# A change to a kernel

A Trainium2 kernel in Tile for eight cores. Each change is traced through the code before it is run; then its result is given, and at the end why.

## The inputs

From the reference program:

~~~python
D_MODEL = 1024
BATCH = 1
SEQ = 1024
DEPTH = 1
GRID_W = 64
CTX_LEN = 256
N_FOURIER_GROUPS = 4
FOURIER_GROUP_W = 128
FOURIER_W = N_FOURIER_GROUPS * FOURIER_GROUP_W
N_HEADS = 8
QK_NOPE = 64
QK_ROPE = 32
HEAD_QK = QK_NOPE + QK_ROPE
V_DIM = 64
Q_LORA = 256
KV_LORA = 128
MLA_W = N_HEADS * V_DIM
N_BRANCH = 2
D_FF = 4 * D_MODEL
D_IN = FOURIER_W + Q_LORA + KV_LORA + QK_ROPE + N_BRANCH * D_MODEL
ROPE_THETA = 10000.0
Q_BLOCK = 128
EPS = 1e-6
kernel_name = "hybrid_fourier_mla_dit_block"
_drawn_inputs = setup_float32
def setup_float32(seed: int = 0) -> dict:
    key = jax.random.key(0)
    ks = jax.random.split(key, 24)
    D, L = D_MODEL, DEPTH
    def w(k, shape, fan_in, mult=1.0):
        return jax.random.normal(k, shape, jnp.float32) * (mult * fan_in ** -0.5)
    def gain(k, shape):
        return 1.0 + 0.05 * jax.random.normal(k, shape, jnp.float32)
    return {
        "x": jax.random.normal(ks[0], (BATCH, SEQ, D), jnp.float32),
        "c": jax.random.normal(ks[1], (BATCH, D), jnp.float32),
        "ctx": jax.random.normal(ks[2], (BATCH, CTX_LEN, D), jnp.float32),
        "c_ctx": jax.random.normal(ks[3], (D,), jnp.float32),
        "ada_w": w(ks[4], (L, D, 6 * D), D, 0.5),
        "ada_b": 0.02 * jax.random.normal(ks[5], (L, 6 * D), jnp.float32),
        "norm1_g": gain(ks[6], (L, D)),
        "norm2_g": gain(ks[7], (L, D)),
        "w_in": w(ks[8], (L, D, D_IN), D),
        "b_gate": 0.02 * jax.random.normal(ks[9], (L, N_BRANCH * D), jnp.float32),
        "w_fourier": w(ks[10], (L, FOURIER_W, D), FOURIER_W),
        "q_norm_g": gain(ks[11], (L, Q_LORA)),
        "w_qb": w(ks[12], (L, Q_LORA, N_HEADS * HEAD_QK), Q_LORA),
        "kv_norm_g": gain(ks[13], (L, KV_LORA)),
        "w_kvb": w(ks[14], (L, KV_LORA, N_HEADS * (QK_NOPE + V_DIM)), KV_LORA),
        "q_gain": gain(ks[15], (L, HEAD_QK)),
        "k_gain": gain(ks[16], (L, HEAD_QK)),
        "w_mla_o": w(ks[17], (L, MLA_W, D), MLA_W),
        "w_out": w(ks[18], (L, D, D), D),
        "w_up": w(ks[19], (L, D, D_FF), D),
        "w_down": w(ks[20], (L, D_FF, D), D_FF),
    }
def setup_float32(seed=0):
    import zlib
    import numpy as np
    out = dict(_drawn_inputs(seed))
    spreads = {}
    factors = {'ctx': 8.0,
     'c_ctx': 6.662,
     'norm1_g': 7.972,
     'b_gate': 23.109,
     'q_norm_g': 8.0,
     'w_qb': 3.945,
     'kv_norm_g': 8.0,
     'q_gain': 8.0,
     'k_gain': 8.0,
     'norm2_g': 4.965}
    for name, (base, spread) in spreads.items():
        noise = np.random.default_rng([zlib.crc32(name.encode()), seed]).standard_normal(out[name].shape)
        drawn = base * np.exp(spread * noise) if base else spread * noise
        out[name] = __import__('jax').numpy.asarray(drawn.astype(out[name].dtype))
    for name, factor in factors.items():
        out[name] = (out[name] * factor).astype(out[name].dtype)
    return out
def setup_inputs():
    return {k: jnp.asarray(v).astype(jnp.bfloat16) for k, v in setup_float32(0).items()}
~~~

## The kernel

This version passes the check below. Parts that the changes do not touch are left out, as marked.

~~~python
import numpy as np
import ml_dtypes
import concourse.bass as bass
from concourse import mybir
BF = mybir.dt.bfloat16
F32 = mybir.dt.float32
F16 = mybir.dt.float16
ACTF = mybir.ActivationFunctionType
ALU = mybir.AluOpType
AX = mybir.AxisListType
CORES = ("core_a", "core_b", "hbm")
KB = 1024
def input_shard_spec():
    return {
        "x": (None, CORES, None),
        "ctx": (None, CORES, None),
        "c": (None, CORES),
        "c_ctx": (CORES,),
        "ada_w": (None, CORES, None),
        "w_qb": (None, None, CORES),
        "w_kvb": (None, None, CORES),
        "w_up": (None, None, CORES),
    }
def rope_tables():
    n = np.arange(1024)
    row, col = (n // 64).astype(np.float32), (n % 64).astype(np.float32)
    freqs = (10000.0 ** (-np.arange(8, dtype=np.float32) / 8)).astype(np.float32)
    ar, ac = row[:, None] * freqs[None], col[:, None] * freqs[None]
    ang = np.concatenate([ar, ar, ac, ac], axis=-1)
    return np.cos(ang).astype(np.float32), np.sin(ang).astype(np.float32)
def constants():
    cos, sin = rope_tables()
# ... lines 33 to 37 left out
    for i in range(32):
        if i < 16:
            xr[64 + i] = cos[rows, i]
            xr[96 + i] = sin[rows, i] * sgn[i]
        else:
            yc[64 + i] = cos[cols, i]
            yc[96 + i] = sin[cols, i] * sgn[i]
# ... lines 45 to 49 left out
    for p in range(8):
        for e in range(2):
            k = slice(128 * p + e, 128 * p + 128, 2)
            cs[p, :, 128 * e : 128 * e + 64] = cn[:512, k]
            cs[p, :, 128 * e + 64 : 128 * e + 128] = sn[:512, k]
# ... lines 55 to 64 left out
    cbh = np.concatenate([ident.astype(np.float16).view(np.uint16), cb.astype(ml_dtypes.bfloat16).view(np.uint16)], axis=1)
    return ktab, qtab, cs.astype(np.float16), cbh.view(ml_dtypes.bfloat16), ch.astype(np.float16)
def kernel(tc, ins, outs):
    nc = tc.nc
    ET = mybir.EngineType
    with tc.manual_schedule(engines={ET.PE, ET.Activation, ET.DVE}):
        _block(tc, nc, ins, outs)
def _block(tc, nc, ins, outs):
    G = [list(range(8))]
# ... lines 74 to 79 left out
    PE, ACT, DVE, POOL, SP = nc.tensor, nc.scalar, nc.vector, nc.gpsimd, nc.sync
    SYNC = mybir.DependencyInfo(mybir.DependencyClass.Sync, mybir.DependencyReason.DATA)
    MUL, ADD, SUB, MAX, MIN = ALU.mult, ALU.add, ALU.subtract, ALU.max, ALU.min
# ... lines 83 to 87 left out
    ):
        def at(shape, dt, name, kb):
            return arena.tile(shape, dt, name=name, offset=int(kb * KB))
        def ps(name, tag, dt=F32):
            bufs = {"s": 3, "t": 2, "f": 2, "v": 1}[tag]
            return psp.tile([128, 512 if dt == F32 else 1024], dt, name=name, tag=tag, bufs=bufs)
        w_g = [at([128, 8, 512], BF, f"w_g{i}", kb) for i, kb in enumerate([0, 8, 16, 80])]
        rsa = at([128, 1024], F32, "rsa", 24)
        g2r = at([128, 1024], F32, "g2r", 28)
# ... lines 97 to 110 left out
        junk1 = at([128, 1024], BF, "junk1", 100)
        snf = at([128, 512], F16, "snf", 102)
        CS = at([128, 4, 256], F16, "CS", 104)
        sd = [[at([128, 4, 256], F16, f"sd{h}{e}", 92 + 4 * h + 2 * e) for e in range(2)] for h in range(2)]
        ZT = at([128, 4, 256], F16, "ZT", 108)
        snk = at([128, 320], F16, "snk", 110)
# ... lines 117 to 122 left out
        U = [at([128, 512], F16, f"U{i}", 122 + i) for i in range(2)]
# ... lines 124 to 144 left out
        xk = at([128, 2560], BF, "xk", 167)
        gf = xf[:].bitcast(F16).rearrange("p (r f) -> p r f", r=8)
        gq = xq[:].bitcast(F16).rearrange("p (r f) -> p r f", r=8)
        gk = xk[:].bitcast(F16).rearrange("p (r f) -> p r f", r=8)
# ... lines 149 to 152 left out
        mp1a = shp.tile([128, 8, 32], F32, name="mp1a")
        mp2a = shp.tile([128, 8, 32], F32, name="mp2a")
        hla = shp.tile([64, 8, 128], BF, name="hla")
        gatt = shp.tile([128, 8, 64], F16, name="gatt")
        cbh = mp.tile([128, 384], BF, name="cbh")
        chh = mp.tile([128, 352], F16, name="chh")
        idh, ident, sel = cbh[:, 0:128].bitcast(F16), cbh[:, 128:256], cbh[:, 256:384]
        C128, nS128, comb = chh[:, 0:128], chh[:, 128:256], chh[:, 256:352]
        nident_t = mp.tile([128, 128], BF, name="nident")
        ones_t = mp.tile([128, 128], BF, name="ones")
        nident, ones = nident_t[:], ones_t[:]
        csil = mp.tile([128, 2], BF, name="csil")
        vecA = mp.tile([56, 128], BF, name="vecA")
        vecs = mp.tile([97, 128], BF, name="vecs")
        qtab = mp.tile([128, 80], F32, name="qtab")
        ktab = mp.tile([128, 64], F32, name="ktab")
        wq = mp.tile([128, 2, 128], BF, name="wq")
        wkv = mp.tile([128, 128], BF, name="wkv")
        loads = []
        def wload(out, in_, depth=3):
            d = SP.dma_start(out=out, in_=in_)
            if len(loads) >= depth:
                tc.add_manual_dep(d.ins, loads[-depth].ins.name, SYNC, reason="prefetch depth")
            loads.append(d)
            return d
        def rows(src):
            return src.rearrange("(r f) -> r f", f=128)
        def kpn(src):
            return src.rearrange("(k p) n -> p k n", p=128)
        SP.dma_start(out=csil[:, 0:1], in_=ins["c"][0].unsqueeze(1))
        ACT.dma_start(out=csil[:, 1:2], in_=ins["c_ctx"][:].unsqueeze(1))
        ACT.preload_act_table_set("natural_log_exp_and_others")
        wload(x_sb[:], ins["x"][0], depth=9)
        for i in range(2):
            wload(ada1[:, 1024 * i : 1024 * i + 1024], ins["ada_w"][0][:, 1024 * i : 1024 * i + 1024], depth=9)
        wload(ctx_sb[:], ins["ctx"][0], depth=9)
        SP.dma_start(out=cbh[:], in_=cbh_d[:, :])
        pid = SP.partition_id()
        eps = mp.tile([128, 4], F32, name="eps")
        bc32 = mp.tile([64, 128], BF, name="bc32")
# ... lines 193 to 199 left out
        ss1 = mp.tile([128, 2], F32, name="ss1")
        ss2 = mp.tile([128, 3], F32, name="ss2")
        st = mp.tile([128, 224], F16, name="st")
        sc = mp.tile([32, 224], F16, name="sc")
        kT = mp.tile([97, 1280], F16, name="kT")
        qT = mp.tile([97, 1024], F16, name="qT")
        V = mp.tile([128, 10, 65], BF, name="V")
# ... lines 207 to 217 left out
        ) as cc:
            sem = list(cc.sems)
            def gather(dst, src, s, pat="R p f -> S p R f"):
                inc = cc.remote_dma_broadcast_einops(dst, src, remote_sem=sem[s], repeat=pat)
                cc.wait_inc(sem[s], inc, acquire=[dst])
            POOL.dma_start(out=vecA[0:48, :], in_=rows(ins["ada_b"][0]))
            POOL.dma_start(out=vecA[48:56, :], in_=rows(ins["norm1_g"][0]))
            POOL.dma_start(out=vecs[83:84, 0:96], in_=ins["k_gain"][0:1, :])
            POOL.dma_start(out=vecs[82:83, :], in_=rows(ins["kv_norm_g"][0]))
            POOL.dma_start(out=vecs[80:82, :], in_=rows(ins["q_norm_g"][0]))
            POOL.dma_start(out=vecs[96:97, 0:96], in_=ins["q_gain"][0:1, :])
            POOL.dma_start(out=vecs[64:80, :], in_=rows(ins["b_gate"][0]))
            POOL.dma_start(out=vecs[0:8, :], in_=rows(ins["norm2_g"][0]))
            win = kpn(ins["w_in"][0])
            def load_qkv(i):
                return wload(w_qkv[:, 2 * i : 2 * i + 2, :], win[:, 2 * i : 2 * i + 2, 512:928], depth=9)
            for i in range(2):
                load_qkv(i)
            wu_d, wd_d = kpn(ins["w_up"][0]), kpn(ins["w_down"][0])
            ce = mp.tile([128, 2], F32, name="ce")
            csl = mp.tile([128, 2], F16, name="csl")
            ACT.activation(out=ce[:], in_=csil[:], func=ACTF.Exp, scale=-1.0)
            DVE.tensor_scalar(out=ce[:], in0=ce[:], scalar1=1.0, scalar2=None, op0=ADD)
            DVE.reciprocal(out=ce[:], in_=ce[:])
            DVE.tensor_tensor(out=csl[:], in0=ce[:], in1=csil[:], op=MUL)
            def warm_pe(n):
                warm = ps("warm", "s")
                for _ in range(n):
                    PE.matmul(warm[:], lhsT=x_sb[:, 0:128], rhs=x_sb[:, 0:512], start=True, stop=True)
            warm_pe(2)
            mps1 = ps("mps1", "f")
            for j in range(16):
                PE.matmul(mps1[:, 2 * j : 2 * j + 2], lhsT=ada1[:, 128 * j : 128 * j + 128], rhs=csl[:], start=True, stop=True)
            mp1 = mp.tile([128, 32], F32, name="mp1")
            mp1_w = DVE.tensor_copy(out=mp1[:], in_=mps1[:, 0:32])
            gather(mp1a[:], mp1[:], 0)
            def late_load(out, in_):
                d = POOL.dma_start(out=out, in_=in_)
                tc.add_manual_dep(d.ins, mp1_w.ins.name, SYNC, reason="gather first")
            for i in range(2, 4):
                d = load_qkv(i)
                tc.add_manual_dep(d.ins, mp1_w.ins.name, SYNC, reason="gather first")
            late_load(out=wkv[:], in_=ins["w_kvb"][0])
            late_load(out=wq[:, :, 0:96], in_=kpn(ins["w_qb"][0]))
            late_load(out=qtab[:], in_=qtab_d[:, :])
            late_load(out=chh[:], in_=chh_d[:, :])
            POOL.tensor_scalar(out=nident, in0=ident, scalar1=-1.0, scalar2=None, op0=MUL)
            for i in range(4):
                d = wload(w_f[:, 2 * i : 2 * i + 2, :], win[:, 2 * i : 2 * i + 2, 0:512])
                if i == 0:
                    tc.add_manual_dep(d.ins, mp1_w.ins.name, SYNC, reason="gather first")
            SP.dma_start(out=ktab[:], in_=ktab_d[bass.ds(pid * 128, 128), :])
            def load_g(c, i):
                return wload(w_g[c][:, 2 * i : 2 * i + 2, :], win[:, 2 * i : 2 * i + 2, 928 + 512 * c : 1440 + 512 * c], depth=4 if c > 1 else 3)
            for i in range(1):
                load_g(0, i)
            ssc = mp.tile([32, 1], F32, name="ssc")
            def rstd(out, bias, **kw):
                ACT.activation(out=out, in_=out, func=ACTF.Ln, bias=bias)
                ACT.activation(out=out, in_=out, func=ACTF.Exp, scale=-0.5)
            ACT.activation(out=junk1[:], in_=x_sb[:], func=ACTF.Square, scale=1.0 / 32.0, accum_out=ss1[:, 0:1])
            rstd(ss1[:, 0:1], eps[:, 0:1])
            ACT.activation(out=junk1[0:32, :], in_=ctx_sb[:], func=ACTF.Square, scale=1.0 / 32.0, accum_out=ssc[:])
            rstd(ssc[:], eps[0:32, 0:1])
            DVE.tensor_scalar(out=xn[:], in0=x_sb[:], scalar1=ss1[:, 0:1], scalar2=None, op0=MUL)
            ACT.activation(out=ctxn[:], in_=ctx_sb[:], func=ACTF.Copy, scale=ssc[:, 0:1])
            warm_pe(2)
            vTA = mp.tile([128, 56], F32, name="vTA")
            vpa = ps("vpa", "v", BF)
            PE.transpose(vpa[:, 0:56], vecA[:], ident[0:56, 0:56])
            DVE.tensor_copy(out=vTA[:], in_=vpa[:, 0:56])
            tps = [ps(f"tp_xn{i}", "t", F16) for i in range(2)]
            for k in range(8):
                PE.transpose(tps[k % 2][:, 128 * (k // 2) : 128 * (k // 2) + 128], xn[:, 128 * k : 128 * k + 128], idh)
            warm_pe(2)
            md1 = mp.tile([128, 32], F32, name="md1")
            DVE.tensor_reduce(out=md1[:], in_=mp1a[:].rearrange("p r j -> p j r"), axis=AX.X, op=ADD)
            m1v = md1[:].rearrange("p (j v) -> p j v", v=2)
            b1 = mp.tile([128, 8, 2], F32, name="b1")
            a1 = mp.tile([128, 8, 2], F32, name="a1")
            DVE.tensor_tensor(out=a1[:], in0=m1v[:, 8:16, :], in1=vTA[:, 8:16].unsqueeze(2).broadcast_to([128, 8, 2]), op=ADD)
            DVE.scalar_tensor_tensor(out=a1[:], in0=a1[:], scalar=1.0, in1=vTA[:, 48:56].unsqueeze(2).broadcast_to([128, 8, 2]), op0=ADD, op1=MUL)
            DVE.tensor_tensor(out=b1[:], in0=m1v[:, 0:8, :], in1=vTA[:, 0:8].unsqueeze(2).broadcast_to([128, 8, 2]), op=ADD)
            for k in range(8):
                src, dst = tps[k % 2][:, 128 * (k // 2) : 128 * (k // 2) + 128], hTs[k % 2][:, k // 2, :]
                if k % 2 == 0:
                    DVE.tensor_scalar(out=dst, in0=src, scalar1=a1[:, k, 0:1], scalar2=b1[:, k, 0:1], op0=MUL, op1=ADD)
                else:
                    ACT.activation(out=dst, in_=src, func=ACTF.Identity, scale=a1[:, k, 0:1], bias=b1[:, k, 0:1])
            tpcs = [ps(f"tp_cn{i}", "s", F16) for i in range(2)]
            pq = ps("pq", "s")
            def pq_mm(k):
                PE.matmul(pq[:, 0:416], lhsT=hTs[k % 2][:, k // 2, :], rhs=w_qkv[:, k, :], start=(k == 0), stop=(k == 7))
            for k in range(8):
                PE.transpose(tpcs[k % 2][:, 32 * (k // 2) : 32 * (k // 2) + 32], ctxn[:, 128 * k : 128 * k + 128], idh[0:32, 0:32])
            kgp = ps("kgp", "f")
            PE.matmul(kgp[:, 0:32], lhsT=sel[0:97, :], rhs=vecs[:, 64:96], start=True, stop=True)
            for k in range(8):
                pq_mm(k)
            for k in range(8):
                src, dst = tpcs[k % 2][:, 32 * (k // 2) : 32 * (k // 2) + 32], hcs[k % 2][:, k // 2, :]
                if k % 2 == 0:
                    DVE.tensor_scalar(out=dst, in0=src, scalar1=a1[:, k, 1:2], scalar2=b1[:, k, 1:2], op0=MUL, op1=ADD)
                else:
                    ACT.activation(out=dst, in_=src, func=ACTF.Identity, scale=a1[:, k, 1:2], bias=b1[:, k, 1:2])
            kgb = mp.tile([128, 64], F32, name="kgb")
            ktg = mp.tile([128, 64], F32, name="ktg")
# ... lines 325 to 335 left out
            vT = mp.tile([128, 97], F32, name="vT")
# ... lines 337 to 342 left out
            junk = mp.tile([128, 256], BF, name="junk")
# ... lines 344 to 348 left out
            krt = mp.tile([128, 2, 2, 8], F32, name="krt")
            kro = mp.tile([128, 32], F32, name="kro")
# ... lines 351 to 355 left out
            DVE.tensor_copy(out=st[:, 128:160], in_=pq[:, 384:416])
            DVE.tensor_tensor(out=st[:, 192:224], in0=kro[:], in1=krt[:].rearrange("p a h e -> p (a h e)"), op=ADD)
            DVE.tensor_copy(out=sc[:, 128:160], in_=pc[0:32, 128:160])
            DVE.tensor_tensor(out=sc[:, 192:224], in0=pc[0:32, 128:160], in1=kgb[0:32, 0:32], op=MUL)
            DVE.tensor_scalar(out=st[:, 0:128], in0=pq[:, 256:384], scalar1=ss2[:, 1:2], scalar2=None, op0=MUL)
            DVE.tensor_scalar(out=sc[:, 0:128], in0=pc[0:32, 0:128], scalar1=ss2[0:32, 2:3], scalar2=None, op0=MUL)
            warm_pe(4)
            qln = mp.tile([128, 256], F16, name="qln")
            ACT.activation(out=qln[:], in_=pq[:, 0:256], func=ACTF.Copy, scale=ss2[:, 0:1])
            tk = ps("tk", "t", F16)
            PE.transpose(tk[0:96, 160:288], st[:, 128:224], idh)
            PE.transpose(tk[0:96, 288:320], sc[:, 128:224], idh[0:32, 0:32])
            PE.transpose(tk[:, 0:128], st[:, 0:128], idh)
            PE.transpose(tk[:, 128:160], sc[:, 0:128], idh[0:32, 0:32])
            ACT.copy(out=snk[0:96, 160:320], in_=tk[0:96, 160:320])
            snk_w = DVE.tensor_scalar(out=snk[:, 0:160], in0=tk[:, 0:160], scalar1=vT[:, 82:83], scalar2=None, op0=MUL)
            gather(gk, snk[:], 1)
            tq = ps("tq", "v", F16)
            for k in range(2):
                PE.transpose(tq[:, 128 * k : 128 * k + 128], qln[:, 128 * k : 128 * k + 128], idh)
            for k in range(2):
                snq_w = DVE.tensor_scalar(out=snq[:, 128 * k : 128 * k + 128], in0=tq[:, 128 * k : 128 * k + 128], scalar1=vT[:, 80 + k : 81 + k], scalar2=None, op0=MUL)
            gather(gq, snq[:], 2)
            for kk in range(2):
                src = wq[:, kk, 64:96].rearrange(kv4, a=2, h=2)
                dst = wq[:, kk, 96:128].rearrange(kv4, a=2, h=2)
                DVE.tensor_copy(out=dst[:, :, 0, :], in_=src[:, :, 1, :])
                DVE.tensor_copy(out=dst[:, :, 1, :], in_=src[:, :, 0, :])
            DVE.tensor_tensor(out=vT[0:64, 96:97], in0=vT[0:64, 96:97], in1=vT[0:64, 83:84], op=MUL)
            qx = mp.tile([128, 16], F32, name="qx")
            qx_w = DVE.tensor_scalar(out=qx[:], in0=qtab[:, 0:16], scalar1=vT[:, 96:97], scalar2=1.0 / 16.0, op0=MUL, op1=MUL)
            for n in range(1, 8):
                d = load_g(n // 4, n % 4)
                if n < 5:
                    tc.add_manual_dep(d.ins, (qx_w if n > 1 else snk_w).ins.name, SYNC, reason="gather first")
            cs_v = cs_d[bass.ds(pid, 1)].rearrange("o (r p) f -> p (o r) f", p=128)
            wload(CS[:], cs_v, depth=4)
            for i in range(4):
                load_g(2, i)
            wf_d, wm_d, wo_d = kpn(ins["w_fourier"][0]), kpn(ins["w_mla_o"][0]), kpn(ins["w_out"][0])
            for i in range(4):
                wload(w_fo[:, i : i + 1, :], wf_d[:, i : i + 1, :], depth=4)
            for i in range(4):
                wload(ada2[:, 1024 * i : 1024 * i + 1024], ins["ada_w"][0][:, 2048 + 1024 * i : 3072 + 1024 * i], depth=4)
            for i in range(4):
                load_g(3, i)
            for i in range(4):
                wload(w_mo[:, i : i + 1, :], wm_d[:, i : i + 1, :], depth=4)
            for i in range(8):
                wload(w_out[:, i : i + 1, :], wo_d[:, i : i + 1, :], depth=4)
            pf = ps("pf", "f")
            for k in range(8):
                PE.matmul(pf[:, 0:512], lhsT=hTs[k % 2][:, k // 2, :], rhs=w_f[:, k, :], start=(k == 0), stop=(k == 7))
            ACT.copy(out=snf[:], in_=pf[:, 0:512])
            gather(gf, snf[:], 3)
            xT = mp.tile([128, 8, 128], BF, name="xT")
            tpx = ps("tp_x", "f", BF)
            for k in range(8):
                PE.transpose(tpx[:, 128 * k : 128 * k + 128], x_sb[:, 128 * k : 128 * k + 128], ident)
            warm_pe(1)
            nb = mp.tile([128, 16], F32, name="nb")
            gates = mp.tile([128, 16, 128], BF, name="gates")
            DVE.tensor_scalar(out=nb[:], in0=vT[:, 64:80], scalar1=-1.0, scalar2=None, op0=MUL)
            def gate_units(c, pg, o):
                def unit(j):
                    for k in range(8):
                        PE.matmul(
                            pg[:, o + 128 * j : o + 128 * j + 128],
                            lhsT=w_g[c][:, k, 128 * j : 128 * j + 128],
                            rhs=hTs[k % 2][:, k // 2, :],
                            start=(k == 0),
                            stop=(k == 7),
                        )
                return [lambda j=j: unit(j) for j in range(4)]
            def gate_copy(c, pg, o):
                DVE.tensor_copy(out=gt[c][:], in_=pg[:, o : o + 512].rearrange("p (j t) -> p j t", j=4))
            def gate_exp(c, js, src):
                for j in js:
                    ACT.activation(out=gt[c][:, j, :], in_=src(j), func=ACTF.Exp, scale=-1.0, bias=nb[:, 4 * c + j : 4 * c + j + 1])
            def gate_add(c):
                DVE.tensor_scalar(out=gt[c][:], in0=gt[c][:], scalar1=1e18, scalar2=1.0, op0=MIN, op1=ADD)
            def gate_ln(c):
                ACT.activation(out=gt[c][:], in_=gt[c][:], func=ACTF.Ln)
            def gate_sg(c):
                ACT.activation(out=gates[:, 4 * c : 4 * c + 4, :], in_=gt[c][:], func=ACTF.Exp, scale=-1.0)
            POOL.tensor_tensor(
                out=table[:],
                in0=qx[:].unsqueeze(2).broadcast_to([128, 16, 64]),
                in1=qtab[:, 16:80].unsqueeze(1).broadcast_to([128, 16, 64]),
                op=MUL,
            )
            tabf = table[:].rearrange("p a b -> p (a b)")
            kvc = mp.tile([128, 256], F16, name="kvc")
            def k_views(ch):
                if ch < 2:
                    r0 = 4 * ch
                    return 512, 4, gk[:, r0 : r0 + 4, 0:128], gk[64:96, r0 : r0 + 4, 160:288], gk[0:32, r0 : r0 + 4, 160:288]
                return 256, 8, gk[:, :, 128:160], gk[64:96, :, 288:320], gk[0:32, :, 288:320]
            kw, ks = [], []
            sqs = sqT + [mp.tile([128, 256], BF, name="sqT2")]
            lnk = lnT + [v1[0]]
            rsk = rsT + [v1[1]]
            sqq = [mp.tile([128, 512], BF, name="sqq0"), sqT[0]]
            def k_mm(ch):
                n, r, kvv, krr, krw = k_views(ch)
                w = ps(f"kw{ch}", "s")
                kw.append(w)
                PE.matmul(w[0:64, 0:n], lhsT=wkv[:, 0:64], rhs=kvv, start=True, stop=True)
                PE.matmul(w[64:96, 0:n], lhsT=idh[64:96, 64:96], rhs=krr, start=True, stop=True, tile_position=(64, 64))
                DVE.tensor_tensor(out=sqs[ch][64:96, 0:n].rearrange("p (r t) -> p r t", r=r), in0=krw, in1=krw, op=MUL)
                if ch == 0:
                    k_sq(0)
                elif ch == 1:
                    DVE.tensor_copy(out=sqs[1][0:64, 0:n], in_=w[0:64, 0:n])
                    DVE.tensor_tensor(out=sqs[1][0:64, 0:n], in0=sqs[1][0:64, 0:n], in1=sqs[1][0:64, 0:n], op=MUL)
            def k_sq(ch):
                n = k_views(ch)[0]
                ACT.activation(out=sqs[ch][0:64, 0:n], in_=kw[ch][0:64, 0:n], func=ACTF.Square)
            def k_ss(ch):
                n = k_views(ch)[0]
                ks.append(ps(f"ks{ch}", "t") if ch < 2 else kw[ch])
                o = 0 if ch < 2 else 256
                ks[ch] = ks[ch][0:96, o : o + n]
                PE.matmul(ks[ch], lhsT=ones[0:96, 0:96], rhs=sqs[ch][0:96, 0:n], start=True, stop=True)
            def k_ln(ch):
                n = k_views(ch)[0]
                ACT.activation(out=lnk[ch][0:96, 0:n], in_=ks[ch], func=ACTF.Ln, bias=eps[0:96, 1:2])
            def k_rs(ch):
                n = k_views(ch)[0]
                ACT.activation(out=rsk[ch][0:96, 0:n], in_=lnk[ch][0:96, 0:n], func=ACTF.Exp, scale=-0.5, bias=eps[0:96, 2:3])
            def k_fin(ch):
                n = k_views(ch)[0]
                DVE.tensor_tensor(out=kT[0:96, 512 * ch : 512 * ch + n], in0=kw[ch][0:96, 0:n], in1=rsk[ch][0:96, 0:n], op=MUL)
            def v_mm(h):
                pv_ = ps(f"pv_{h}", "v")
                for i in range(5):
                    kt = 5 * h + i
                    lhs = gk[:, kt, 0:128] if kt < 8 else kvc[:, 128 * (kt - 8) : 128 * (kt - 8) + 128]
                    PE.matmul(pv_[:, 64 * i : 64 * i + 64], lhsT=lhs, rhs=wkv[:, 64:128], start=True, stop=True)
                ACT.copy(out=V[:, 5 * h : 5 * h + 5, 0:64], in_=pv_[:, 0:320].rearrange("p (k d) -> p k d", k=5))
            qw, qs, pu = [], [], []
            def q_mm(ch):
                w = ps("qw0", "v") if ch == 0 else qw1t
                qw.append(w)
                for kk in range(2):
                    PE.matmul(w[:, 0:512], lhsT=wq[:, kk, :], rhs=gq[:, 4 * ch : 4 * ch + 4, 128 * kk : 128 * kk + 128], start=(kk == 0), stop=(kk == 1))
            def q_sq(ch):
                ACT.activation(out=sqq[ch][0:96, :], in_=qw[ch][0:96, 0:512], func=ACTF.Square)
            def q_ss(ch):
                qs.append(ps(f"qs{ch}", "t")[:])
                PE.matmul(qs[ch], lhsT=ones[0:96, :], rhs=sqq[ch][0:96, :], start=True, stop=True)
            def q_ln(ch):
                ACT.activation(out=lnQ[ch][:], in_=qs[ch], func=ACTF.Ln, bias=eps[:, 1:2])
            def q_rs(ch):
                ACT.activation(out=rsQ[ch][:], in_=lnQ[ch][:], func=ACTF.Exp, scale=-0.5, bias=eps[:, 3:4])
            def q_tab(ch):
                DVE.tensor_tensor(out=U[ch][:], in0=qw[ch][:, 0:512], in1=tabf[:, 512 * ch : 512 * ch + 512], op=MUL)
            def q_pu(ch):
                pu.append(ps(f"pu{ch}", "ts"[ch]))
                PE.matmul(pu[ch][0:96, :], lhsT=comb, rhs=U[ch][:], start=True, stop=True)
            def q_fin(ch):
                DVE.tensor_tensor(out=qT[0:96, 512 * ch : 512 * ch + 512], in0=pu[ch][0:96, :], in1=rsQ[ch][0:96, :], op=MUL)
            fy = mp.tile([128, 4, 128], F16, name="fy")
            mf = mp.tile([128, 8, 128], BF, name="mf")
            for h in range(2):
                for e in range(2):
                    f = slice(256 * h, 256 * h + 256)
                    POOL.tensor_tensor(out=sd[h][e][:], in0=gf[:, 0:4, f], in1=gf[:, 4:8, f], op=SUB if e else ADD)
            def dft_unit(pz, h, g):
                for e in range(2):
                    o = 256 * g + 128 * e
                    for r in range(4):
                        PE.matmul(pz[:, o : o + 128], lhsT=sd[h][e][:, r, 128 * g : 128 * g + 128], rhs=CS[:, r, 128 * e : 128 * e + 128], start=(r == 0), stop=(r == 3))
            def dft_out(pz, h):
                DVE.tensor_copy(out=ZT[:, 2 * h : 2 * h + 2, :], in_=pz[:].rearrange("p (g t) -> p g t", g=2))
            def dft2(tag):
                py = ps("py", tag)
                for g in range(4):
                    z = ZT[:, g, :].rearrange("p (e c m) -> p e c m", e=2, c=2)
                    PE.matmul(py[:, 128 * g : 128 * g + 128], lhsT=C128, rhs=z[:, :, 0, :], start=True, stop=False)
                    PE.matmul(py[:, 128 * g : 128 * g + 128], lhsT=nS128, rhs=z[:, :, 1, :], start=False, stop=True)
                return py
            def dft2_out(py):
                ACT.activation(out=fy[:].rearrange("p g (m e) -> p g e m", e=2), in_=py[:, 0:512].rearrange("p (g e m) -> p g e m", g=4, e=2), func=ACTF.Copy, scale=float((1024 * 128) ** -0.5))
            DVE.tensor_copy(out=kvc[:].rearrange("p (r t) -> p r t", r=8), in_=gk[:, :, 128:160])
            qw1t = ps("qw1", "f")
            pg0 = ps("pg0", "f")
            g0u = gate_units(0, pg0, 0)
            k_mm(0)
            k_mm(1)
            k_ss(0)
            k_ln(0)
            k_rs(0)
            k_mm(2)
            DVE.tensor_copy(out=xT[:], in_=tpx[:].rearrange("p (k t) -> p k t", k=8))
            q_mm(0)
            q_sq(0)
            q_mm(1)
            k_fin(0)
            q_tab(0)
            q_ss(0)
            q_ln(0)
            q_rs(0)
            g0u[0]()
            q_pu(0)
            q_tab(1)
            g0u[1]()
            k_ss(1)
            k_ln(1)
            k_rs(1)
            k_sq(2)
            q_fin(0)
            g0u[2]()
            atts = mp.tile([128, 8, 64], F16, name="atts")
            mx, mb, pvs = {}, {}, {}
            def sc_ctx(pair):
                c = ps(f"scx{pair}", "s")
                m = mx[pair]
                for i in range(2):
                    qt = 2 * pair + i
                    PE.matmul(c[:, 256 * i : 256 * i + 256], lhsT=qT[0:96, 128 * qt : 128 * qt + 128], rhs=kT[0:96, 1024:1280], start=True, stop=True)
                DVE.tensor_reduce(out=m[:, :, 2], in_=c[:].rearrange("p (i k) -> p i k", i=2), axis=AX.X, op=MAX)
            def sc_x(pair, i, h):
                qt = 2 * pair + i
                t = ps(f"sc{qt}_{h}", {(1, 0): "v", (1, 1): "t"}.get((qt, h), "s"))
                PE.matmul(t[:], lhsT=qT[0:96, 128 * qt : 128 * qt + 128], rhs=kT[0:96, 512 * h : 512 * h + 512], start=True, stop=True)
                DVE.tensor_reduce(out=mx[pair][:, i, h : h + 1], in_=t[:], axis=AX.X, op=MAX)
            def sc_max(pair):
                b = mb[pair] = mp.tile([128, 2], BF, name=f"mb{pair}", tag="mb", bufs=2)
                DVE.tensor_reduce(out=b[:], in_=mx[pair][:], axis=AX.X, op=MAX)
            def sc_part(pair, n):
                if n == 0:
                    mx[pair] = mp.tile([128, 2, 3], F32, name=f"mx{pair}", tag="mx", bufs=2)
                if n == 4:
                    sc_ctx(pair)
                    sc_max(pair)
                else:
                    sc_x(pair, n % 2, n // 2)
            def maxrow(pair):
                pr = ps(f"pr{pair}", "s")
                for i in range(2):
                    PE.matmul(pr[96:97, 128 * i : 128 * i + 128], lhsT=mb[pair][:, i : i + 1], rhs=nident, start=True, stop=True)
                ACT.copy(out=qT[96:97, 256 * pair : 256 * pair + 256], in_=pr[96:97, 0:256])
            def st_exp(n):
                pair, kk = n // 5, n % 5
                t = ps(f"st{pair}_{kk}", "t")
                for i in range(2):
                    kt = 2 * kk + i
                    PE.matmul(t[:, 256 * i : 256 * i + 256], lhsT=kT[0:97, 128 * kt : 128 * kt + 128], rhs=qT[0:97, 256 * pair : 256 * pair + 256], start=True, stop=True)
                ACT.activation(out=Pb[n % 4][:], in_=t[:], func=ACTF.Exp)
# ... lines 606 to 619 left out
            def normalise(pair):
                pvc = mp.tile([128, 2, 65], F32, name=f"pvc{pair}", tag="pvc", bufs=2)
                ACT.copy(out=pvc[:], in_=pvs[pair][:, 0:130].rearrange("p (j d) -> p j d", j=2))
                rec = mp.tile([128, 2], F32, name=f"rec{pair}", tag="rec", bufs=2)
                DVE.reciprocal(out=rec[:], in_=pvc[:, :, 64])
                bank["att"] = DVE.tensor_tensor(out=atts[:, 2 * pair : 2 * pair + 2, :], in0=pvc[:, :, 0:64], in1=rec[:].unsqueeze(2).broadcast_to([128, 2, 64]), op=MUL)
            mp2 = mp.tile([128, 32], F32, name="mp2")
            bank = {}
            def mod2_mm():
                bank["m2"] = ps("mps2", "f")
                for j in range(32):
                    PE.matmul(bank["m2"][:, j : j + 1], lhsT=ada2[:, 128 * j : 128 * j + 128], rhs=csl[:, 0:1], start=True, stop=True)
            def mod2_out():
                DVE.tensor_copy(out=mp2[:], in_=bank["m2"][:, 0:32])
                gather(mp2a[:], mp2[:], 4)
            def g_unit(c, j):
                if j % 2 == 0:
                    bank[c, j // 2] = ps(f"pg{c}_{j // 2}", "t" if (c, j) == (1, 0) else "f")
                for k in range(8):
                    PE.matmul(
                        bank[c, j // 2][:, 128 * (j % 2) : 128 * (j % 2) + 128],
                        lhsT=w_g[c][:, k, 128 * j : 128 * j + 128],
                        rhs=hTs[k % 2][:, k // 2, :],
                        start=(k == 0),
                        stop=(k == 7),
                    )
            def g_exp(c, h):
                gate_exp(c, (2 * h, 2 * h + 1), lambda j: bank[c, h][:, 128 * (j % 2) : 128 * (j % 2) + 128])
            def z_unit(h, g):
                if g == 0:
                    bank["z", h] = ps(f"pz{h}", "f")
                dft_unit(bank["z", h], h, g)
            def py_unit():
                bank["y"] = dft2("f")
            def pfo_unit(h, half):
                if half == 0:
                    bank["fo", h] = ps(f"pfo{h}", "s")
                for j in (2 * half, 2 * half + 1):
                    for g in range(4):
                        PE.matmul(bank["fo", h][:, 128 * j : 128 * j + 128], lhsT=w_fo[:, g, 512 * h + 128 * j : 512 * h + 128 * j + 128], rhs=fy[:, g, :], start=(g == 0), stop=(g == 3))
            def mf_out(h):
                DVE.tensor_tensor(out=mf[:, 4 * h : 4 * h + 4, :], in0=bank["fo", h][:].rearrange("p (j t) -> p j t", j=4), in1=gates[:, 4 * h : 4 * h + 4, :], op=MUL)
            def g_fill(c):
                f = [(lambda j=j: g_unit(c, j), [lambda j=j: g_exp(c, j // 2)] if j % 2 and c < 3 else []) for j in range(4)]
                f[3] = f[3] + ({1: [None, lambda: gate_add(c), lambda: gate_ln(c), lambda: gate_sg(c)], 2: [None, lambda: gate_add(c)], 3: []}[c],)
                return f
            def z_fill(h):
                return [(lambda: z_unit(h, 0), []), (lambda: z_unit(h, 1), [lambda: dft_out(bank["z", h], h)])]
            fill = g_fill(1) + z_fill(0) + z_fill(1)
            fill += [(mod2_mm, [mod2_out])] + g_fill(2)[0:2] + [(py_unit, [lambda: dft2_out(bank["y"])])] + g_fill(2)[2:4]
# ... lines 670 to 672 left out
            def fill_drain():
                while drains:
                    drains.pop(0)()
            def fill_pe(n):
                for _ in range(n):
                    fill_drain()
                    if fill:
                        f, d, *p = fill.pop(0)
                        f()
                        drains.extend(d)
                        if p:
                            posts.extend(p[0])
            def fill_post():
                if posts:
                    p = posts.pop(0)
                    if p is not None:
                        p()
            def g0_exp(*js):
                gate_exp(0, js, lambda j: pg0[:, 128 * j : 128 * j + 128])
# ... lines 692 to 725 left out
            def pv_step(n):
                pv_mm(n)
                if n % 5 == 4:
                    normalise(n // 5)
            def ga_posts():
                g_exp(3, 0)
                g_exp(3, 1)
                gate_ln(2)
                gate_sg(2)
            for n in range(20):
                if n == 14:
                    md2 = mp.tile([128, 32], F32, name="md2")
                    DVE.tensor_reduce(out=md2[:], in_=mp2a[:].rearrange("p r j -> p j r"), axis=AX.X, op=ADD)
                    DVE.tensor_tensor(out=md2[:], in0=md2[:], in1=vTA[:, 16:48], op=ADD)
                    g1, b2, g2 = md2[:, 0:8], md2[:, 8:16], md2[:, 24:32]
                    a2 = mp.tile([128, 8], F32, name="a2")
                    DVE.scalar_tensor_tensor(out=a2[:], in0=md2[:, 16:24], scalar=1.0, in1=vT[:, 0:8], op0=ADD, op1=MUL)
                    b2h = mp.tile([128, 8], BF, name="b2h")
                    DVE.tensor_copy(out=b2h[:], in_=b2)
# ... lines 745 to 762 left out
            ga_posts()
            inc = cc.remote_dma_broadcast_einops(gatt[:], atts[:], remote_sem=sem[5], rearrange="R p S f -> S p R f")
            cc.wait_inc(sem[5], inc, acquire=[gatt[:]])
            assert not (fill or posts or drains)
            for i in range(4):
                wload(w_up[:, 2 * i : 2 * i + 2, :], wu_d[:, 2 * i : 2 * i + 2, :], depth=4)
            def load_dn(n):
                q, i = n // 8, n % 8
                return wload(w_dn[q][:, 4 * i : 4 * i + 4, :], wd_d[:, 4 * i : 4 * i + 4, 256 * q : 256 * q + 256])
            for n in range(9):
                d = load_dn(n)
                if 5 <= n < 8:
                    tc.add_manual_dep(d.ins, bank["att"].ins.name, SYNC, reason="exchange first")
# ... lines 776 to 796 left out
            bu = mp.tile([128, 4], F32, name="bu")
            DVE.tensor_copy(out=bu[:], in_=bup[:, 0:4])
            for h in range(4):
                pao = ps(f"pao{h}", "tf"[h // 2])
                sl = slice(2 * h, 2 * h + 2)
                for j in (2 * h, 2 * h + 1):
                    for g in range(4):
                        PE.matmul(pao[:, 128 * (j % 2) : 128 * (j % 2) + 128], lhsT=w_mo[:, g, 128 * j : 128 * j + 128], rhs=attT[:, g, :], start=(g == 0), stop=(g == 3))
                DVE.tensor_tensor(out=ya[:, sl, :], in0=pao[:, 0:256].rearrange("p (j t) -> p j t", j=2), in1=gates[:, 8 + 2 * h : 10 + 2 * h, :], op=MUL)
                DVE.tensor_tensor(out=yT[:, sl, :], in0=ya[:, sl, :], in1=mf[:, sl, :], op=ADD)
            pxt = [ps(f"px{i}", "sssv"[i]) for i in range(4)]
            def wo_mm(j, k):
                PE.matmul(
                    pxt[j // 2][:, 128 * (j % 2) : 128 * (j % 2) + 128],
                    lhsT=w_out[:, k, 128 * j : 128 * j + 128],
                    rhs=yT[:, k, :],
                    start=(k == 0 and j % 2 == 0),
                    stop=(k == 7 and j % 2 == 1),
                    skip_group_check=True,
                )
# ... lines 817 to 819 left out
            for jp in range(4):
                for k in range(0 if jp > 1 else 4, 8):
                    for j in (2 * jp, 2 * jp + 1):
                        wo_mm(j, k)
                for j in (2 * jp, 2 * jp + 1):
                    DVE.scalar_tensor_tensor(out=x2T[:, j, :], in0=pxt[jp][:, 128 * (j % 2) : 128 * (j % 2) + 128], scalar=g1[:, j : j + 1], in1=xT[:, j, :], op0=MUL, op1=ADD)
                    xa = ACT.activation(out=x2a[:, j, :], in_=x2T[:, j, :], func=ACTF.Copy, scale=a2[:, j : j + 1])
                    if j < 2:
                        gather(xh[j], x2a[:, j, :], 12 + j)
                if jp:
                    gather(xh[1 + jp], x2a[:, 2 * jp : 2 * jp + 2, :].rearrange("p j t -> p (j t)"), 13 + jp)
            for n in range(9, 12):
                d = load_dn(n)
                tc.add_manual_dep(d.ins, xa.ins.name, SYNC, reason="gathers first")
            for jp in range(4):
                ACT.activation(out=x2s[:, 2 * jp : 2 * jp + 2, :], in_=x2T[:, 2 * jp : 2 * jp + 2, :], func=ACTF.Square)
            def up_mm(t, f, h, k):
                v = xh[k] if k < 2 else xh[1 + k // 2]
                o = 0 if k < 2 else 128 * (k % 2)
                PE.matmul(t[:], lhsT=w_up[:, k, 128 * f : 128 * f + 128], rhs=v[:, 4 * h : 4 * h + 4, o : o + 128], start=(k == 0), stop=(k == 7))
            def up_out(n, t, f, h):
                rt, rl = rts[n % 2], rls[n % 2]
                rl3 = rl[:].rearrange("p (r t) -> p r t", r=4)
                dst = uS[max(f - 1, 0)][:, 4 * h : 4 * h + 4, 128 * (f == 1) : 128 * (f == 1) + 128]
                DVE.tensor_tensor(out=rt[:], in0=t[:], in1=rsa[:, 512 * h : 512 * h + 512], op=MUL)
                ACT.activation(out=rl[:], in_=rt[:], func=ACTF.Relu, bias=bu[:, f : f + 1])
                return lambda: DVE.tensor_tensor(out=dst, in0=rl3, in1=rl3, op=MUL)
            def u_send(i):
                inc = cc.remote_dma_broadcast_einops(uv[i], uS[i][:], remote_sem=sem[18 + i], rearrange="R p S f -> S p R f")
                cc.wait_inc(sem[18 + i], inc, acquire=[uv[i]])
            grp = [(f, h) for f in range(2) for h in range(2)]
            pup = [ps(f"pup{i}", "ttfs"[i]) for i in range(4)]
            for k in range(8):
# ... lines 853 to 859 left out
                if k == 1:
                    DVE.tensor_copy(out=x2r[:], in_=x2p[:])
                    x2q = mp.tile([128, 128], BF, name="x2q")
                    with nc.allow_low_precision("same rounding as the squares"):
                        DVE.tensor_reduce(out=x2q[:], in_=x2s[:].rearrange("p j t -> p t j"), axis=AX.X, op=ADD)
                if k == 3:
                    pss = ps("pss", "s")
# ... lines 867 to 869 left out
                    hl = mp.tile([64, 128], BF, name="hl")
                    DVE.tensor_copy(out=hl[:], in_=rs2[0:64, :])
                    rw = DVE.tensor_tensor(out=hl[32:64, :], in0=rs2[32:64, :], in1=hl[32:64, :], op=SUB)
                    gather(hla[:], hl[:], 17)
                if k == 6:
                    for h in range(2):
# ... lines 876 to 878 left out
            for n in range(12, 32):
                d = load_dn(n)
                if n < 15:
                    tc.add_manual_dep(d.ins, rw.ins.name, SYNC, reason="gather first")
# ... lines 883 to 901 left out
            def u_chunk(k):
                r, i = k // 4, k % 4
                return uv[max(i - 1, 0)][:, r, 128 * (i == 1) : 128 * (i == 1) + 128]
            kparts = [[4 * r + i for r in range(8) for i in p] for p in ((0, 1), (2,), (3,))]
            def down(t, q, part, lo=0, n=256):
                kp = range(32) if part is None else kparts[part]
                for a, k in enumerate(kp):
                    PE.matmul(
                        t[:, 0:n],
                        lhsT=u_chunk(k),
                        rhs=w_dn[q][:, k, lo : lo + n],
                        start=(not part and a == 0),
                        stop=(part in (None, 2) and a == len(kp) - 1),
                    )
            def emit(i, t, q, lo=0, n=256):
                c = 256 * q + lo
                tm, os_ = tms[i % 2], oss[q][:, lo : lo + n]
                DVE.tensor_tensor(out=tm[:, 0:n], in0=t[:, 0:n], in1=g2r[:, c : c + n], op=MUL)
                d = DVE.tensor_tensor(out=os_, in0=tm[:, 0:n], in1=x2r[:, c : c + n], op=ADD)
                gather(og[q][:, :, lo : lo + n], os_, 6 + i)
                return d
            def store(q):
                return SP.dma_start(out=out_v[:, :, 256 * q : 256 * q + 256], in_=og[q])
            pd = [ps("pd0", "t"), ps("pd1", "t")]
            for q, part in [(0, 0), (0, 1), (1, 0), (0, 2), (1, 1), (1, 2)]:
# ... lines 927 to 930 left out
            for q in (2, 3):
                for h in range(2):
                    t = ps(f"pd{q}{h}", "s")
                    lo, n = ((0, 128), (128, 128))[h] if q == 2 else ((0, 192), (192, 64))[h]
                    down(t, q, None, lo, n)
                    ow = emit(2 * q - 2 + h, t, q, lo, n)
            d = store(2)
            tc.add_manual_dep(d.ins, ow.ins.name, SYNC, reason="exchange first")
            store(3)
~~~

## The check

Each version is built for the chip and then run in the instruction-level simulator with its race detector on. The run must end, and the outputs must be finite and agree with the reference within bounds. A version can fail by a data race, a semaphore race, a deadlock, NaN or inf, wrong values, a read of memory that it has not written, or a refusal by the build. The simulator fills memory that was never written with NaN and refuses most reads of bytes that still belong to an earlier tile. Tile gives a tile its slot at its first write; tiles of one tag take their slots in the order in which the code first writes them, while other ready work may be reordered; a deadlock over slots is found when the kernel is built.

## Change 1, to the kernel above

~~~diff
--- before.py
+++ after.py
@@ -268,7 +268,7 @@
                     tc.add_manual_dep(d.ins, mp1_w.ins.name, SYNC, reason="gather first")
             SP.dma_start(out=ktab[:], in_=ktab_d[bass.ds(pid * 128, 128), :])
             def load_g(c, i):
-                return wload(w_g[c][:, 2 * i : 2 * i + 2, :], win[:, 2 * i : 2 * i + 2, 928 + 512 * c : 1440 + 512 * c], depth=4 if c > 1 else 3)
+                return wload(w_g[c][:, 2 * i : 2 * i + 2, :], win[:, 2 * i : 2 * i + 2, 928 + 512 * c : 1440 + 512 * c], depth=(3, 5, 4, 4)[c])
             for i in range(1):
                 load_g(0, i)
             ssc = mp.tile([32, 1], F32, name="ssc")
@@ -407,7 +407,6 @@
             for k in range(8):
                 PE.matmul(pf[:, 0:512], lhsT=hTs[k % 2][:, k // 2, :], rhs=w_f[:, k, :], start=(k == 0), stop=(k == 7))
             ACT.copy(out=snf[:], in_=pf[:, 0:512])
-            gather(gf, snf[:], 3)
             xT = mp.tile([128, 8, 128], BF, name="xT")
             tpx = ps("tp_x", "f", BF)
             for k in range(8):
@@ -547,7 +546,9 @@
             k_ln(0)
             k_rs(0)
             k_mm(2)
-            DVE.tensor_copy(out=xT[:], in_=tpx[:].rearrange("p (k t) -> p k t", k=8))
+            xT_w = DVE.tensor_copy(out=xT[:], in_=tpx[:].rearrange("p (k t) -> p k t", k=8))
+            gather(gf, snf[:], 3)
+            tc.add_manual_dep(cc.last_trigger.ins, xT_w.ins.name, SYNC, reason="gate weights first")
             q_mm(0)
             q_sq(0)
             q_mm(1)
~~~

### Trace

1. The hunks in order.
 - `load_g`: the `depth` argument becomes `(3, 5, 4, 4)[c]`. The only value that differs is c = 1, which goes from 3 to 5. It touches the SP loads into `w_g[1]`, 8 KiB per partition at arena offset 8.
 - `gather(gf, snf[:], 3)` is removed from its place after `ACT.copy(out=snf[:], ...)`. It touches `snf`, `gf` (a view of `xf`) and `sem[3]`.
 - After `k_mm(2)` the `xT` copy is bound to `xT_w`. The same gather then appears, with a manual dependency from `cc.last_trigger` on `xT_w`.

2. Hunk one, loads by hand. `for n in range(1, 8)` calls `load_g(n // 4, n % 4)`. So n = 1..3 loads c = 0 with depth 3, and n = 4..7 loads c = 1 with depth 5.
 - For n = 4 the dependency goes to `loads[-5]`, a load traced earlier, instead of `loads[-3]`. The list is far longer than 5 by then, so the index is in range.
 - n = 4 also keeps its `qx_w` dependency, because `n < 5`.
 - c = 2 and c = 3 keep depth 4, and c = 0 keeps 3.
 Could a looser throttle lose a needed order? The edge goes to an earlier load with another destination, for prefetch depth. The reads of `w_g[1]` in `g_unit(1, j)` are ordered by the tile accesses, with the load traced before them. This only changes how many loads are in flight.

3. Hunk two, what leaves with the gather. The helper is `inc = cc.remote_dma_broadcast_einops(dst, src, remote_sem=sem[s], repeat=pat)` followed by `cc.wait_inc(sem[s], inc, acquire=[dst])`. So two things move: the send of `snf`, and the wait on `sem[3]` that publishes `gf` as written. Any reader of `gf` must be traced after the `wait_inc` to be given an edge from it.

4. Hunk three, the source and the new names. `snf` is written by `ACT.copy(out=snf[:], in_=pf[:, 0:512])`, which stays before the moved send. `junk1` at 100 covers 100 to 102, and `snf` starts at 102. No printed write between the two places goes to `snf`. `xT_w` is bound two lines before its use and is a DVE instruction reading `tpx`, whose transposes are traced earlier. `cc.last_trigger` is read straight after the gather; its definition is not printed, so nothing is rested on it. Can the new edge form a cycle? `xT_w` needs the PE transposes and the DVE work ahead of it (`kvc` and the `k_mm` instructions), which use `gk` and not `gf`. No cycle is seen on the printed lines.

5. Who reads `gf`, and where? The search gives one printed reader, after `fy` and `mf` are created and before `def dft_unit`:
 `POOL.tensor_tensor(out=sd[h][e][:], in0=gf[:, 0:4, f], in1=gf[:, 4:8, f], op=SUB if e else ADD)`.
 Is this inside a function called later? No. It stands in two plain loops, `for h in range(2)` and `for e in range(2)`, at the level of the surrounding code, so it is traced when reached.
 The order after the change is:
 - `ACT.copy(out=snf...)`
 - `xT`, `tpx`, the gate helpers, the POOL `table` product, the k and q helpers
 - the four POOL `sd` instructions
 - `DVE.tensor_copy(out=kvc...)`, `k_mm(0)`, ..., `k_mm(2)`, the `xT` copy
 - `gather(gf, snf[:], 3)`.
 The reader now precedes the gather that writes those bytes.

6. The loops by hand. (h, e) = (0, 0) reads ranks 0..3 and 4..7, columns 0..255, and adds. (0, 1) subtracts the same operands. (1, 0) and (1, 1) take columns 256..511. Together all 8 × 512 fp16 values per partition are read, 8 KiB, all of which the gather should supply.
 Could a dependency still hold `sd` back until the data lands? Dependencies follow the traced access history. At these reads no gather into `gf` has been traced, so no read-after-write edge on `sem[3]` exists. What does exist is the reverse: the later write of `gf` waits for its readers. The POOL `table` instruction before `sd` orders nothing on `sem[3]` either.

7. Could the bytes hold valid data some other way? `gf` is `xf[:].bitcast(F16)`, an arena tile. No printed line traced before these reads writes `xf`. Lines 149 to 152 and 207 to 217 are left out; whatever they do, they precede the computation of `snf` and cannot supply its gathered result. So `sd` reads bytes that were never written, or an earlier arena tile's bytes, on every schedule. Downstream, `dft_unit` would feed them through `ZT`, `fy` and `mf` to the output.

8. The remaining places: `sem[3]` has one gather and one wait, so its count is unchanged. `gk` and `gq` keep their gathers before their readers.

9. Weighing. The depth change and the manual edge close. The certain fault is the POOL `sd` read of `gf` ahead of its gather. It is met at the read itself, before NaN or wrong values could reach an output. The forecast is a refused read of unwritten or foreign memory; a race with an incoming remote write or NaN downstream is second.

Verdict before the run: it reads memory that it has not written, or goes out of bounds (chance of passing: 3 in 100).

### Result

The version read memory that it had not written, or went out of bounds.

~~~text
concourse.bass_interp.WorkerFailure: Worker process crashed during simulation: 2 (exit code 1), 3 (exit code 1), 4 (exit code 1), 5 (exit code 1), 6 (exit code 1), 7 (exit code 1)
Worker 2 raised RuntimeError: Attempt to read data for sbuf tensor xf_186 (id: 84) accessed memory that's uninitialized
(The other workers' errors are in this exception's `raised`, and on stderr.)
~~~

## Trying a fix

Step 5 found this fault: the four POOL `sd` instructions read `gf`, the view of `xf` that the message calls `xf_186`, before its gather is traced. Moving those reads behind the later gather supplies the wait on `sem[3]` and keeps the delayed send.

~~~diff
--- before.py
+++ after.py
@@ -517,8 +517,4 @@
             fy = mp.tile([128, 4, 128], F16, name="fy")
             mf = mp.tile([128, 8, 128], BF, name="mf")
-            for h in range(2):
-                for e in range(2):
-                    f = slice(256 * h, 256 * h + 256)
-                    POOL.tensor_tensor(out=sd[h][e][:], in0=gf[:, 0:4, f], in1=gf[:, 4:8, f], op=SUB if e else ADD)
             def dft_unit(pz, h, g):
                 for e in range(2):
@@ -550,4 +546,8 @@
             gather(gf, snf[:], 3)
             tc.add_manual_dep(cc.last_trigger.ins, xT_w.ins.name, SYNC, reason="gate weights first")
+            for h in range(2):
+                for e in range(2):
+                    f = slice(256 * h, 256 * h + 256)
+                    POOL.tensor_tensor(out=sd[h][e][:], in0=gf[:, 0:4, f], in1=gf[:, 4:8, f], op=SUB if e else ADD)
             q_mm(0)
             q_sq(0)
~~~

All four `sd` products now follow the `wait_inc` that acquires `gf`, and still precede every call of `dft_unit`. The remaining risk is arena order: a tile first written between the old and new places might overlap `xf` or `sd`, whose offsets are partly left out. The delayed send could also expose a cycle. Neither shows on the printed lines, so a pass is likely. Chance of passing: 87 in 100.

The patched version passed the check.

The run confirms that the reads, once traced behind the gather, meet the check; it was not run on a chip. The patch cures the fault and gives up no part of the change: the delayed send, its dependency on `xT_w` and the depth of 5 all stay. The patched run holds the depth hunk and the manual dependency together; no run tested either alone. The code shows no other printed place to mend.

## Why change 1 failed

The rule, settled from the tools' source: `cc.wait_inc` executes nothing by default, and of this core's reads and writes of the acquired buffers only the later ones wait for the count. Before the change the gather stood directly after `ACT.copy(out=snf[:], ...)`, above the loops, which made the reads wait. A chip would be harmed too: the code's order makes `sd` from whatever bytes were left in SBUF, and `dft_unit` uses it.

The trace in hindsight. The forecast was right, by the true cause. Step 5 decided it, by noting that the `sd` loops are not inside a deferred function; step 6 added that the edge left is the later write waiting for the readers. Both hold. Step 7 left "never written" or an earlier tile's bytes open; the message says uninitialized. Step 4 rested nothing on `cc.last_trigger`, whose definition is not printed; the patched version keeps that edge and the depth change, so together they do not break the check.

To carry over. When a gather with its `wait_inc` is moved later in the code, find every read and write of the destination between the old place and the new one, including plain loops that stand among function definitions and are traced on the spot. Whichever of them needs the gathered data, or must come after its arrival, has to be traced behind the moved wait.
